# A change to a kernel

A Trainium2 kernel in raw Bass. Each change is traced through the code before it is run; then its result is given, and at the end why.

## The inputs

From the reference program:

~~~python
D_MODEL = 1024
BATCH = 1
SEQ = 1024
DEPTH = 1
DEC_BATCH = 8
DEC_SEQ = 4
PAST_LEN = 4096
PAGE_SIZE = 128
POOL_WINDOWS = (2, 4, 8, 16)
N_POOL_GROUPS = len(POOL_WINDOWS)
POOL_WIDTH = D_MODEL // 2
POOL_GROUP = POOL_WIDTH // N_POOL_GROUPS
POOL_HIST = max(POOL_WINDOWS) - 1
ATTN_GROUPS = ((128, 1), (512, 4), (2048, 16))
N_ATTN_GROUPS = len(ATTN_GROUPS)
HEAD_DIM = 64
HEADS_PER_GROUP = D_MODEL // 256
GROUP_WIDTH = HEADS_PER_GROUP * HEAD_DIM
ROPE_THETA = 10000.0
QB = 128
D_FF = 11 * D_MODEL // 4
CONV_W = 3
RMS_EPS = 1e-6
GATE_OFF = POOL_WIDTH + 3 * N_ATTN_GROUPS * GROUP_WIDTH
IN_WIDTH = GATE_OFF + 2 * D_MODEL
kernel_name = 'hybrid_pool_dilated_attn_convffn_step'
_drawn_inputs = setup_inputs
def setup_inputs(seed: int = 0) -> dict:
    key = jax.random.key(seed)
    ks = iter(jax.random.split(key, 32))
    def nrm(shape, scale):
        return scale * jax.random.normal(next(ks), shape, jnp.float32)
    wb = [min(w, PAST_LEN) for w, _ in ATTN_GROUPS]
    kvs = (DEPTH, DEC_BATCH)
    hd = (HEADS_PER_GROUP, HEAD_DIM)
    return {
        'x_prompt': nrm((BATCH, SEQ, D_MODEL), 1.0),
        'x_sample': nrm((DEC_BATCH, DEC_SEQ, D_MODEL), 1.0),
        'state_pool': nrm((DEPTH, DEC_BATCH, POOL_HIST, POOL_WIDTH), 1.0),
        'cache_k_w128': nrm(kvs + (wb[0],) + hd, 1.0),
        'cache_v_w128': nrm(kvs + (wb[0],) + hd, 1.0),
        'cache_k_w512': nrm(kvs + (wb[1],) + hd, 1.0),
        'cache_v_w512': nrm(kvs + (wb[1],) + hd, 1.0),
        'cache_k_w2048': nrm(kvs + (wb[2],) + hd, 1.0),
        'cache_v_w2048': nrm(kvs + (wb[2],) + hd, 1.0),
        'state_ffn_conv': nrm((DEPTH, DEC_BATCH, CONV_W - 1, 2 * D_FF), 1.0),
        'norm_mix_pre': 1.0 + nrm((DEPTH, D_MODEL), 0.05),
        'norm_mix_post': 1.0 + nrm((DEPTH, D_MODEL), 0.05),
        'norm_ffn_pre': 1.0 + nrm((DEPTH, D_MODEL), 0.05),
        'norm_ffn_post': 1.0 + nrm((DEPTH, D_MODEL), 0.05),
        'w_in': nrm((DEPTH, D_MODEL, IN_WIDTH), D_MODEL ** -0.5),
        'b_gate': nrm((DEPTH, 2 * D_MODEL), 0.1),
        'pool_w': nrm((DEPTH, N_POOL_GROUPS, POOL_GROUP, POOL_GROUP), POOL_GROUP ** -0.5),
        'pool_scale': 1.0 + nrm((DEPTH, POOL_WIDTH), 0.1),
        'w_branch_pool': nrm((DEPTH, POOL_WIDTH, D_MODEL), POOL_WIDTH ** -0.5),
        'w_branch_attn': nrm((DEPTH, GROUP_WIDTH, D_MODEL), GROUP_WIDTH ** -0.5),
        'w_out': nrm((DEPTH, D_MODEL, D_MODEL), D_MODEL ** -0.5),
        'ffn_w_up': nrm((DEPTH, D_MODEL, 2 * D_FF), D_MODEL ** -0.5),
        'ffn_conv_w': nrm((DEPTH, CONV_W, 2 * D_FF), CONV_W ** -0.5),
        'ffn_conv_b': nrm((DEPTH, 2 * D_FF), 0.02),
        'ffn_w_down': nrm((DEPTH, D_FF, D_MODEL), D_FF ** -0.5),
    }
def setup_inputs(seed=0):
    import zlib
    import numpy as np
    out = dict(_drawn_inputs(seed))
    spreads = {}
    factors = {'ffn_conv_b': 3.542}
    for name, (base, spread) in spreads.items():
        noise = np.random.default_rng([zlib.crc32(name.encode()), seed]).standard_normal(out[name].shape)
        drawn = base * np.exp(spread * noise) if base else spread * noise
        out[name] = __import__('jax').numpy.asarray(drawn.astype(out[name].dtype))
    for name, factor in factors.items():
        out[name] = (out[name] * factor).astype(out[name].dtype)
    return out
~~~

## The kernel

This version passes the check below. Parts that the changes do not touch are left out, as marked.

~~~python
from contextlib import ExitStack
import numpy as np
import concourse.bass as bass
from concourse import mybir
F32 = mybir.dt.float32
F32R = mybir.dt.float32r
ALU = mybir.AluOpType
ACT = mybir.ActivationFunctionType
AX_X = mybir.AxisListType.X
P = 128
D = 1024
KC = D // P
TP = 1024
NB, NT = 8, 4
TS = NB * NT
T = TP + TS
PAST = 4096
NH, DH = 4, 64
GW = NH * DH
# ... lines 20 to 26 left out
F = 2816
FC = F // P
SCALE = DH ** -0.5
EPS = 1e-6
NTILE = 9
LAST = T - P
OWN = P - TS
# ... lines 34 to 37 left out
NPAR_A, NPAR_B = 20 + 4 * FC, 4 * FC
# ... lines 39 to 49 left out
    both = np.concatenate([cos, -sin, sin], axis=1)
    rows = np.stack([first_token(g, u) + STRIDE[g] * np.arange(P) for g in range(NG) for u in range(NU)]
                    + [np.arange(LAST, T)])
# ... lines 53 to 66 left out
def build(nc, io):
    ctx = ExitStack()
    with ctx:
        def sem(name):
            return ctx.enter_context(nc.semaphore(name))
# ... lines 72 to 87 left out
        bgate, pscale, cb = cols[:, 0:16], cols[:, 16:20], cols[:, 20:20 + 2 * FC]
        taps = [cols[:, c:c + 2 * FC] for c in (NPAR_A, NPAR_A + 2 * FC, 20 + 2 * FC)]
# ... lines 90 to 94 left out
        prstd = sb("prstd", [P, 2, NTILE])
        PNAT = sb.end()
        pnat = sb("pnat", [HIST + TS, PW])
        sat = sb("sat", [TS, GW])
# ... lines 99 to 105 left out
        assert sb.end() == PNAT + 4 * D
# ... lines 107 to 120 left out
        xnat = sb("xnat", [P, NTILE, D])
# ... lines 122 to 138 left out
        xr = [sb(f"xr{s}", [P, D]) for s in range(4)]
        hn = [sb(f"hn{s}", [P, D]) for s in range(2)]
# ... lines 141 to 143 left out
        Y = X_END
# ... lines 145 to 171 left out
        gb = sb("gb", [P, D])
        junk = sb("junk", [P, D])
# ... lines 174 to 180 left out
        ba_stage = sb("ba_stage", [P, 2, D])
        ba_hi = sb("ba_hi", [P, 2, D], F32R)
        ba_lo = sb("ba_lo", [P, 2, D], F32R)
# ... lines 184 to 196 left out
        ptail = sb("ptail", [P, 4, HIST + TS])
# ... lines 198 to 211 left out
        attnT_hi = sb("attnT_hi", [P, 2, T], F32R)
        attnT_lo = sb("attnT_lo", [P, 2, T], F32R)
        wo_stage = [sb(f"wo_stage{k}", [P, D]) for k in range(4)]
        assert sb.end() <= Y
        sb = at(HT)
        wo_hi = sb("wo_hi", [P, KC, D], F32R)
        wo_lo = sb("wo_lo", [P, KC, D], F32R)
        assert sb.end() <= V
        mg_hi = [at(TW + 4 * KC * P * (3 + 2 * s))(f"mg_hi{s}", [P, KC, P], F32R) for s in range(2)]
        mg_lo = at(Z)("mg_lo", [P, KC, T], F32R)
        row = at(PNAT)("row", [P, D])
        sb = at(Z + 4 * KC * T)
        gpost = sb("gpost", [P, D])
        gb2 = sb("gb2", [P, D])
        h2_hi = at(Z)("h2_hi", [P, KC, T], F32R)
        h2_lo = at(Y)("h2_lo", [P, KC, T], F32R)
        CW_ = 2 + TP + NB * 6
        sb = at(HT)
        cext = [sb(f"cext{s}", [P, CW_]) for s in range(2)]
        cacc = [sb(f"cacc{s}", [P, T]) for s in range(2)]
        cgel = sb("cgel", [P, T])
        cact = [sb(f"cact{s}", [P, T]) for s in range(2)]
        chist = sb("chist", [P, 2, P])
        ctail = [sb(f"ctail{s}", [P, 2 + 2 * NB]) for s in range(2)]
        cnat = sb("cnat", [2 + 2 * NB, 2, P])
        sb0, sb1 = sb, at(Y)
        slots = list(enumerate((sb0, sb0, sb1, sb1)))
        wd_stage = [sb(f"wd_stage{s}", [P, D]) for s, sb in slots]
        wd_hi = [sb(f"wd_hi{s}", [P, D], F32R) for s, sb in slots]
        wd_lo = [sb(f"wd_lo{s}", [P, D], F32R) for s, sb in slots]
        as_stage = [sb(f"as_stage{s}", [P, 3 * P]) for s, sb in slots]
        as_hi = [sb(f"as_hi{s}", [P, 3 * P], F32R) for s, sb in slots]
# ... lines 244 to 250 stand in the diff
        PS = ctx.enter_context(nc.psum_tensor("PS", [P, 8, 512], F32))
        zs = nc.dram_tensor("zs", (NG, TS, QKV), F32, kind="Internal").ap()
        zv = nc.dram_tensor("zv", (NG - 1, TP, GW), F32, kind="Internal").ap()
        os_ = nc.dram_tensor("os", (NG, TP, OW), F32, kind="Internal").ap()
        ats = nc.dram_tensor("ats", (TS * NH, DH), F32, kind="Internal").ap()
        acts = nc.dram_tensor("acts", (F, T), F32, kind="Internal").ap()
        xp, xs = io["x_prompt"][0], io["x_sample"].rearrange("b t d -> (b t) d")
        w_in = io["w_in"][0].rearrange("(k p) n -> p k n", p=P)
        w_bp = io["w_branch_pool"][0].rearrange("(k p) n -> p k n", p=P)
        w_ba = io["w_branch_attn"][0].rearrange("(k p) n -> p k n", p=P)
        w_out = io["w_out"][0].rearrange("(k p) n -> p k n", p=P)
        w_up = io["ffn_w_up"][0].rearrange("(k p) n -> p k n", p=P)
        w_dn = io["ffn_w_down"][0].rearrange("(k p) n -> k p n", p=P)
        yp, ys = io["y_prompt"][0], io["y_sample"].rearrange("b t d -> (b t) d")
        caches = [(io[f"cache_k_w{w}"][0].rearrange("b w h d -> b w (h d)"),
                   io[f"cache_v_w{w}"][0].rearrange("b w h d -> b w (h d)")) for w, _ in WINDOWS]
        outs = {(n, g, s): io[f"{n}{WINDOWS[g][0]}_{s}"][0].rearrange("b w h d -> b w (h d)")
                for n in "kv" for g in range(NG) for s in "ps"}
        def rows_of(dram, g, u):
            if g == 0:
                return dram[u * P:u * P + P, :]
            if g == 1:
                return dram.rearrange("(n p r) c -> n r p c", p=P, r=4)[u % 2, u // 2]
            return dram.rearrange("(p r) c -> r p c", r=8)[u]
        def tokens(x, g, u, k):
            if u == NU:
                return x[:, k, LAST:T]
            t0, step = first_token(g, u), STRIDE[g]
            if step == 1:
                return x[:, k, t0:t0 + P]
            return x[:, k, t0:t0 + step * (P - 1) + 1:step]
        def stored(g, u):
# ... lines 283 to 296 left out
        def tile_of(n):
            return (TP, TS) if n == 8 else (n * P, P)
# ... lines 299 to 381 left out
        s_exp = sem("s_exp")
        s_pT_out = sem("s_pT_out")
        sv_in = [sem(f"sv_in{g}") for g in range(NG)]
        s_pv = sem("s_pv")
        s_oT = sem("s_oT")
        ats_out = sem("ats_out")
        wo_hi_done = sem("wo_hi_done")
        wo_lo_done = sem("wo_lo_done")
        mg_hi_done = sem("mg_hi_done")
        mg_done = sem("mg_done")
        o_mm = sem("o_mm")
        o_ss = sem("o_ss")
        o_rms = sem("o_rms")
        o_step = sem("o_step")
        o_x2 = sem("o_x2")
        chist_in = sem("chist_in")
        chist_t = sem("chist_t")
        cedge = sem("cedge")
        conv0 = [sem(f"conv0{s}") for s in range(2)]
        conv_step = sem("conv_step")
        conv_done = [sem(f"conv_done{s}") for s in range(2)]
        gelu_done = sem("gelu_done")
        act_ready = sem("act_ready")
        act_out = [sem(f"act_out{s}") for s in range(2)]
        ctail_done = sem("ctail_done")
        ctail_t = sem("ctail_t")
        cnat_done = sem("cnat_done")
        cnat_out = sem("cnat_out")
        wd_in = [sem(f"wd_in{s}") for s in range(4)]
        wd_hi_done = sem("wd_hi_done")
        wd_lo_done = sem("wd_lo_done")
        wd_used = sem("wd_used")
        f_mm = sem("f_mm")
# ... lines 415 to 421 stand in the diff
        NPAIR = PAIR_UP + FC
        N_STATE = 2 * NG + 1 + NB
        N_CACHE = 2 * NG * NB + 1
        block = ctx.enter_context(nc.Block())
        @block.sync
        def _(sp):
            def load_x(a):
                lo, hi = ((0, 2), (2, 4), (4, 8))[a]
                rows = xp[lo * P:hi * P].rearrange("(n p) d -> p n d", p=P)
                sp.dma_start(xnat[:, lo:hi, :], rows).then_inc(x_in[a], 16)
            def load_xr(n):
                if n >= 4:
                    sp.wait_ge(hn_ready[0], n - 3)
                if n < 8:
                    sp.dma_start(xr[n % 4][:, :], xp[n * P:n * P + P]).then_inc(xr_in[n % 4], 16)
                else:
                    sp.dma_start(xr[0][0:OWN, :], xp[LAST:TP]).then_inc(xr_in[0], 16)
                    sp.dma_start(xr[0][OWN:P, :], xs).then_inc(xr_in[0], 16)
            def load_qw(g, part, k):
                q, width = g * 16 + 8 * part + k, (GW, 2 * GW)[part]
                c0 = PW + g * QKV + (2 * GW, 0)[part]
                need(sp, qw_lo, q - 3)
                sp.dma_start(qw_stage[k % 4][:, 0:width], w_in[:, k, c0:c0 + width]).then_inc(qw_in[k % 4], 16)
            load_xr(0)
            load_xr(1)
            for k in range(4):
                load_qw(0, 0, k)
            load_xr(2)
            load_xr(3)
            for k in range(4, KC):
                load_qw(0, 0, k)
            load_xr(4)
            load_xr(5)
# ... lines 455 to 552 left out
            def load_ga(i):
                for a in range(2):
                    c0 = GATE + D + (2 * i + a) * P
# ... lines 556 to 577 left out
            sp.dma_start(xnat[0:TS, 8, :], xs).then_inc(x_in[2], 16)
# ... lines 579 to 582 left out
                load_tw(q + 1, 1, w_up[:, :, bass.ds(f * P + F, P)], KC)
            def load_history(f):
                sp.wait_ge(chist_t, f)
                sp.dma_start(chist[0:2 * NB, :, :], ch[:, bass.ds(f, 1)].rearrange("r o a p -> r (o a) p")).then_inc(chist_in, 16)
            load_up(0)
            sp.wait_ge(pool_set, 2)
            load_history(0)
            def shift(dst, src):
                sp.dma_start(dst, src).then_inc(cache_out, 16)
            with sp.Fori(0, NB) as b:
                for a, name in ((0, "k"), (1, "v")):
                    load_up(b * 2 + (a + 1))
                    load_history(b * 2 + (a + 1))
                    for g, (w, _) in enumerate(WINDOWS):
                        shift(outs[name, g, "s"][bass.ds(b, 1), 0:w - NT, :], caches[g][a][bass.ds(b, 1), NT:w, :])
            shift(io["pool_s"][0, :, 0:HIST - NT, :], io["state_pool"][0, :, NT:HIST, :])
            with sp.Fori(2 * NB, FC - 1) as f:
                load_up(f + 1)
                load_history(f + 1)
            def load_down(q):
                G, f = DOWN[q]
                slot, c0 = q % NWD, 3 * P * G
                wide = min(3 * P, T - c0)
                if q >= NWD:
                    sp.wait_ge(wd_lo_done, q - NWD + 1)
                if G == 0:
                    sp.wait_ge(act_out[f % 2], 16 * (f // 2 + 1))
                sp.dma_start(wd_stage[slot][:, :], w_dn[f]).then_inc(wd_in[slot], 16)
                sp.dma_start(as_stage[slot][:, 0:wide], acts[f * P:f * P + P, c0:c0 + wide]).then_inc(wd_in[slot], 16)
            load_down(0)
            load_down(1)
            for s in range(2):
                sp.wait_ge(tp_done[s], NPAIR)
# ... lines 616 to 625 stand in the diff
            for s in range(4):
                sp.wait_ge(vn_out[s], vn_stored(2, NU))
            sp.wait_ge(state_out, 16 * N_STATE)
            sp.wait_ge(cache_out, 16 * N_CACHE)
            sp.wait_ge(cnat_out, 32 * FC)
        @block.gpsimd
        def _(pool):
            pool.memset(eps[:, :], EPS).then_inc(pool_set, 1)
            def store_v(g, u):
                pool.wait_ge(v_ready, g * NTILE + u + 1)
                if u == NU:
                    pool.dma_start(zs[g, :, 2 * GW:QKV], vsm[OWN:P, :]).then_inc(zsm_out, 16)
                elif g == 0:
                    pool.dma_start(outs["v", 0, "p"][0], vr[u][:, :]).then_inc(v_out, 16)
                else:
                    pool.dma_start(zv[g - 1, u * P:u * P + P, :], vnat[u % 4][:, :]).then_inc(vn_out[u % 4], 16)
                    if g == 2 or u >= 4:
                        r0 = u * P if g == 2 else (u - 4) * P
                        pool.dma_start(outs["v", g, "p"][0, r0:r0 + P, :], vnat[u % 4][:, :]).then_inc(vn_out[u % 4], 16)
            def store_qk(g, j):
                pool.wait_ge(rope_done, g * NTILE + j + 1)
                if j == 0:
                    pool.dma_start(zs[g, :, 0:2 * GW], zr[0][OWN:P, :]).then_inc(zsm_out, 16)
                else:
                    pool.dma_start(keep_rows(outs["k", g, "p"][0], g, j - 1), zr[j % 3][:, GW:2 * GW]).then_inc(zr_out[j % 3], 16)
            def store_attn(g, u):
                n = g * NU + u
                pool.wait_ge(a_out, n + 1)
                pool.dma_start(rows_of(os_[g], g, u), ost[n % 4][:, :]).then_inc(ost_out[n % 4], 16)
            def sample_product(g, b):
                n = g * NB + b
                pool.wait_ge(sk_in[n % 2], 32 * (n // 2 + 1))
                k = kt[n % 2][:, 0:1, :].to_broadcast([P, NT, GW]) if g == 0 else kt[n % 2][:, :, :]
                pool.tensor_tensor(qb[n % 2][:, :, :], k, qb[n % 2][:, :, :], ALU.mult).then_inc(s_prod, 1)
# ... lines 660 to 666 left out
            for g in range(NG):
                for n in range(NTILE):
                    if g or n >= NU - 1:
                        store_v(g, n)
                    if g and n % 2 and n < NU:
                        beat(g - 1, 9 + n // 2)
                for j in range(NTILE):
                    beat(g, j)
            for j in range(9, 13):
                beat(NG - 1, j)
            def state(dst, src):
                pool.dma_start(dst, src).then_inc(state_out, 16)
            pool.wait_ge(zsm_out, 32 * NG)
            for g, (w, _) in enumerate(WINDOWS):
                for a, name in ((1, "k"), (2, "v")):
                    state(outs[name, g, "s"][:, w - NT:w, :],
                          zs[g, :, a * GW:(a + 1) * GW].rearrange("(b t) c -> b t c", t=NT))
            pool.wait_ge(p_nat, 1)
            state(io["pool_p"][0, 0], pnat[0:HIST, :])
            for b in range(NB):
                state(io["pool_s"][0, b, HIST - NT:HIST, :], pnat[HIST + NT * b:HIST + NT * (b + 1), :])
            pool.wait_ge(s_oT, 2)
            pool.dma_start(ats, oacc[:, :]).then_inc(ats_out, 16)
            pool.wait_ge(o_mm, 9 + 2)
            pool.memset(chist[:, :, :], 0.0).then_inc(pool_set, 1)
            with pool.Fori(0, FC // 2) as i:
                for s in range(2):
                    f = i * 2 + s
                    pool.wait_ge(act_ready, f + 1)
                    pool.dma_start(acts[bass.ds(f * P, P), :], cact[s][:, :]).then_inc(act_out[s], 16)
                    pool.wait_ge(cnat_done, f + 1)
                    cp = io["conv_p"][0, 0].rearrange("i (a f p) -> i f a p", a=2, p=P)
                    cs = io["conv_s"][0].rearrange("b i (a f p) -> (b i) f a p", a=2, p=P)
# ... lines 700 to 709 stand in the diff
                pe.nop().then_inc(s, n)
            for s in ht_turned:
                credit(s, 2)
            credit(s_pv, 3)
            credit(o_mm, 2)
            def turn_tile(u, tiles, n, s, bank):
                pe.wait_ge(hn_ready[u], n + 1)
                pe.wait_ge(ht_done[u], n + 1)
                for c in range(KC):
                    last = pe.transpose(PS[:, bank + c // 4, (c % 4) * P:(c % 4 + 1) * P],
                                        tiles[s][:, c * P:(c + 1) * P], ident[:, :])
                last.then_inc(ht_turned[u], 1)
            def v_slot(g, n):
                bank = n % 2
                if n >= 2:
                    pe.wait_ge(v_ready, g * NTILE + n - 1)
                else:
                    need(pe, rope_done, g * NTILE - 1 + n)
                if g == 0:
                    pe.wait_ge(ht_done[0], n + 1 + 2)
                for k in range(KC):
                    if n == 0:
                        pe.wait_ge(qw_lo, g * 16 + k + 1)
                    for i, (x, w) in enumerate(((hT_hi, wv_hi), (hT_hi, wv_lo), (hT_lo, wv_hi))):
                        last = pe.matmul(PS[:, bank, 0:GW], tokens(x, 0, n, k), w[:, k, :],
                                         start=(k == 0 and i == 0), stop=(k == KC - 1 and i == 2))
                last.then_inc(v_done, 1)
            def qk_slot(g, j):
                bank = (j + 1) % 2
                if j >= 2:
                    pe.wait_ge(rope_done, g * NTILE + j - 1)
                else:
                    pe.wait_ge(v_ready, g * NTILE + 8 + j)
# ... lines 743 to 761 left out
            def score_unit(g, u):
# ... lines 763 to 765 left out
                for h in range(NH):
                    c, hh = divmod(h, 2)
                    half = slice(hh * DH, hh * DH + DH)
# ... lines 769 to 828 left out
            def channels(pair, s, kc, x_hi, x_lo, free, copied, between=None, first=None):
                bank = 3 * s if first is None else first
                pe.wait_ge(tw_lo_done, pair * 2 + (s + 1 + 2))
# ... lines 832 to 879 left out
            for m in range(4):
                last = pe.transpose(PS[0:HIST + TS, 7, m * P:(m + 1) * P], ptail[:, m, :], ident[:, :])
# ... lines 882 to 915 left out
            def turn_sample():
                pe.wait_ge(s_rows_in, 16 * (NG * NH + 2 * NT * NH + 1))
                pe.wait_ge(c_lo, 4 + 1)
                for c in range(2):
                    last = pe.transpose(PS[:, 7, c * TS:(c + 1) * TS], sat[:, c * P:(c + 1) * P], ident[0:TS, 0:TS])
# ... lines 921 to 947 left out
            def out_tile(n):
                t0, rows = tile_of(n)
# ... lines 950 to 962 left out
            def turn_out(n):
                rows, bank = tile_of(n)[1], 6 if n == 8 else 4 + 2 * (n % 2)
# ... lines 965 to 992 left out
                last.then_inc(tp_done[0], 1)
            def up(f, first=False):
                if first:
                    up_first()
                pe.wait_ge(chist_in, f * 16 + 16)
                pe.wait_ge(cedge, f)
                for a in range(2):
                    last = pe.transpose(PS[:, 6, a * P:(a + 1) * P], chist[:, a, :], ident[:, :])
                last.then_inc(chist_t, 1)
                if not first:
                    channels(f + PAIR_UP, 0, KC, h2_hi, h2_lo, conv0[0], f, first=3)
                if not first:
                    turn_tails(f - 1)
                channels(f + PAIR_UP, 1, KC, h2_hi, h2_lo, conv0[1], f, first=0)
            up(0, True)
            up(1)
            with pe.Fori(2, FC) as f:
                up(f)
            turn_tails(FC - 1)
            pe.wait_ge(conv0[0], FC)
            pe.wait_ge(conv0[1], FC)
            pe.wait_ge(cnat_done, FC)
            for G in range(3):
                tiles = [(3 * G + x, (3 * G + x) % 4, x * P) for x in range(3)]
                def part(f, n, pair, t0):
                    slot, rows = (G * FC + f) % NWD, tile_of(n)[1]
                    for j, (x, w) in enumerate(((as_hi, wd_hi), (as_hi, wd_lo), (as_lo, wd_hi))):
                        for b in range(2):
                            mm = pe.matmul(PS[0:rows, 2 * pair + b, :], x[slot][:, t0:t0 + rows], w[slot][:, b * 512:(b + 1) * 512],
                                           start=(f == 0 and j == 0), stop=(f == FC - 1 and j == 2))
                    return mm
                for f in range(FC - LATE):
                    pe.wait_ge(wd_lo_done, G * FC + f + 1)
                    for n, pair, t0 in tiles:
                        if f == 0 and n >= 4:
                            pe.wait_ge(f_free, n - 3)
                        mm = part(f, n, pair, t0)
                    mm.then_inc(wd_used, 1)
                for n, pair, t0 in tiles:
                    for f in range(FC - LATE, FC):
                        pe.wait_ge(wd_lo_done, G * FC + f + 1)
                        mm = part(f, n, pair, t0)
                        if n % 3 == 2:
                            mm.then_inc(wd_used, 1)
                        elif f == FC - 1:
                            mm.then_inc(f_mm, 1)
        @block.scalar
        def _(act):
            def credit(s, n):
                act.nop().then_inc(s, n)
            credit(ss_done, 1)
            credit(sig_done, 1)
            def split_turned(u, n):
                t0, c0 = (TP, OWN) if n == 8 else (n * P, 0)
                bank = 2 + 2 * u + 2 * (n % 2)
                act.wait_ge(ht_turned[u], n + 1 + 2)
                act.activation(hT_hi[:, :, t0:t0 + P - c0],
                               PS[:, bank:bank + 2, :].rearrange("p b (c t) -> p (b c) t", t=P)[:, :, c0:P],
                               ACT.Copy).then_inc(ht_hi[u], 1)
            act.dma_start(ident[:, :], io["c_ident"]).then_inc(ident_in, 16)
            act.dma_start(gb[:, :], io["norm_mix_pre"][0].partition_broadcast(P)).then_inc(gain_in, 16)
            for dst, src in ((mask[:, :], io["c_mask"].rearrange("p b k -> p (b k)")), (smask[:, :], io["c_smask"]), (count[:, :, :], io["c_count"]),
                             (par_a[0:16, :], io["b_gate"][0].rearrange("(j p) -> j p", p=P)),
                             (par_a[16:20, :], io["pool_scale"][0].rearrange("(j p) -> j p", p=P)),
                             (par_a[20:20 + 2 * FC, :], io["ffn_conv_b"][0].rearrange("(j p) -> j p", p=P)),
                             (par_a[20 + 2 * FC:NPAR_A, :], io["ffn_conv_w"][0, 2].rearrange("(j p) -> j p", p=P)),
                             (par_b[:, :], io["ffn_conv_w"][0, 0:2].rearrange("a (j p) -> (a j) p", p=P))):
                act.dma_start(dst, src).then_inc(const_in, 16)
            def square(n):
                act.wait_ge(xr_in[n % 4], 16 * (n // 4 + 1 + (n == 8)))
                act.wait_ge(ss_done, n + 1)
                act.activation(junk[:, :], xr[n % 4][:, :], ACT.Square, accum_out=ss[:, 0, n:n + 1]).then_inc(ss_done, 1)
                act.wait_ge(ss_done, n + 2)
                act.activation(rms[:, 0, n:n + 1], ss[:, 0, n:n + 1], ACT.Sqrt, bias=eps[:, 0:1], scale=1.0 / D)\
                   .then_inc(rms_done[0], 1)
            def split_qw(g, part, k):
                width, dst = ((GW, wv_hi), (2 * GW, wqk_hi))[part]
                act.wait_ge(qw_in[k % 4], g * 64 + 16 * (2 * part + k // 4 + 1))
                if k == 0:
                    need(act, (v_done, qk_done)[part], g * NTILE)
                act.activation(dst[:, k, :], qw_stage[k % 4][:, 0:width], ACT.Copy).then_inc(qw_hi, 1)
# ... lines 1074 to 1132 left out
            def split_tw(pair, s, kc):
                act.wait_ge(tw_in[s], pair * 16 + 16)
                act.wait_ge(tp_done[s], pair)
                act.activation(tw_hi[s][:, 0:kc, :], tw_stage[s][:, 0:kc, :], ACT.Copy).then_inc(tw_hi_done, 1)
            def pool_ext(m):
# ... lines 1138 to 1143 left out
                act.activation(pext[:, 16 + 2 * BW:16 + TP], PS[:, 3 * s + 2, 0:BW - TS], ACT.Copy)
                act.activation(pext[:, 16 + TP:EW].rearrange("p (b t) -> p b t", t=20)[:, :, 16:20],
                               PS[:, 3 * s + 2, BW - TS:BW].rearrange("p (b t) -> p b t", t=NT), ACT.Copy)
                act.activation(pext[:, 16 + TP:EW].rearrange("p (b t) -> p b t", t=20)[:, :, 1:16],
                               PS[:, 6, m * P:m * P + NB * HIST].rearrange("p (b t) -> p b t", t=HIST), ACT.Copy)
                act.activation(ptail[:, m, :], PS[:, 3 * s + 2, BW - TS - HIST:BW], ACT.Copy).then_inc(p_ext, 1)
# ... lines 1150 to 1198 left out
            act.activation(pnat[:, :], PS[0:HIST + TS, 7, :], ACT.Copy).then_inc(p_nat, 1)
# ... lines 1200 to 1237 left out
            act.activation(attnT_hi[:, :, TP:T], PS[:, 7, 0:2 * TS].rearrange("p (c t) -> p c t", c=2), ACT.Copy).then_inc(c_hi, 1)
# ... lines 1239 to 1244 left out
            def split_merged(n):
                t0, rows = tile_of(n)
                act.wait_ge(o_mm, n + 1)
                act.activation(mg_hi[n % 2][:, :, 0:rows], merged[:, :, t0:t0 + rows], ACT.Copy).then_inc(mg_hi_done, 1)
            def post_norm(n):
                rows = tile_of(n)[1]
# ... lines 1251 to 1255 left out
                act.activation(row[0:rows, :], PS[0:rows, 2 * (n % 2):2 * (n % 2) + 2, :].rearrange("p b n -> p (b n)"), ACT.Square,
                               accum_out=pss[0:rows, 0, n:n + 1]).then_inc(o_ss, 1)
                act.wait_ge(o_ss, n + 1)
                act.activation(prms[0:rows, 0, n:n + 1], pss[0:rows, 0, n:n + 1], ACT.Sqrt, bias=eps[0:rows, 0:1],
                               scale=1.0 / D).then_inc(o_rms, 1)
            def pre_norm(n):
                rows = tile_of(n)[1]
                act.wait_ge(o_x2, n + 1 + 2)
                act.activation(row[0:rows, :], xnat[0:rows, n, :], ACT.Square, accum_out=ss[0:rows, 1, n:n + 1]).then_inc(ss_done, 1)
                act.wait_ge(ss_done, n + 1 + 10)
                act.activation(rms[0:rows, 1, n:n + 1], ss[0:rows, 1, n:n + 1], ACT.Sqrt, bias=eps[0:rows, 0:1],
                               scale=1.0 / D).then_inc(rms_done[1], 1)
            def out_turned(n):
                t0, rows = tile_of(n)
# ... lines 1270 to 1293 left out
            def split_down(q):
# ... lines 1295 to 1297 left out
                if q >= NWD:
                    act.wait_ge(wd_used, q - NWD + 1)
                act.activation(wd_hi[slot][:, :], wd_stage[slot][:, :], ACT.Copy)
                act.activation(as_hi[slot][:, 0:wide], as_stage[slot][:, 0:wide], ACT.Copy).then_inc(wd_hi_done, 1)
            def up(f, last):
                for a in range(2):
# ... lines 1304 to 1312 left out
                    act.activation(cext[a][:, 2 + 2 * BW:2 + TP], PS[:, bank + 2, 0:BW - TS], ACT.Copy)
                    act.activation(cext[a][:, 2 + TP:CW_].rearrange("p (b t) -> p b t", t=6)[:, :, 2:6],
                                   PS[:, bank + 2, BW - TS:BW].rearrange("p (b t) -> p b t", t=NT), ACT.Copy)
                    act.activation(ctail[a][:, 0:2], PS[:, bank + 2, BW - TS - 2:BW - TS], ACT.Copy)
                    act.activation(ctail[a][:, 2:2 + 2 * NB].rearrange("p (b t) -> p b t", t=2),
                                   PS[:, bank + 2, BW - TS:BW].rearrange("p (b t) -> p b t", t=NT)[:, :, 2:4], ACT.Copy)\
# ... lines 1319 to 1321 left out
                    act.activation(cacc[a][:, :], PS[:, bank:bank + 3, 0:BW], ACT.Identity,
                                   scale=taps[2][:, bass.ds(f + a * FC, 1)], bias=cb[:, bass.ds(f + a * FC, 1)])\
# ... lines 1324 to 1332 left out
            with act.Fori(1, FC - 1) as f:
                up(f, False)
            up(FC - 1, True)
            for G in range(3):
                for q in range(G * FC + 2, min((G + 1) * FC + 2, len(DOWN))):
                    split_down(q)
                for x in range(3):
                    n = 3 * G + x
                    pair = n % 4
                    if x < 2:
                        act.wait_ge(f_mm, 2 * G + x + 1)
                    else:
                        act.wait_ge(wd_used, (G + 1) * FC)
                    rows = tile_of(n)[1]
                    act.activation(fjunk[0:rows, :], PS[0:rows, 2 * pair:2 * pair + 2, :].rearrange("p b n -> p (b n)"), ACT.Square,
                                   accum_out=pss[0:rows, 1, n:n + 1]).then_inc(o_ss, 1)
                    act.wait_ge(o_ss, 9 + n + 1)
                    act.activation(prms[0:rows, 1, n:n + 1], pss[0:rows, 1, n:n + 1], ACT.Sqrt, bias=eps[0:rows, 0:1],
                                   scale=1.0 / D).then_inc(o_rms, 1)
        @block.vector
        def _(dve):
# ... lines 1354 to 1362 left out
            def reciprocals(u, part, lo, hi):
                dve.wait_ge(rms_done[u], part)
                dve.reciprocal(rstd[:, u, lo:hi], rms[:, u, lo:hi]).then_inc(rstd_done[u], 1)
                dve.wait_ge(rstd_done[u], part)
            def scale(u, n, tiles, gain):
                dve.wait_ge(ht_turned[u], n + 1)
                dve.scalar_tensor_tensor(tiles[n % 2][:, :], xr[n % 4][:, :] if u == 0 else xnat[:, n, :], rstd[:, u, n:n + 1], gain[:, :],
                                         ALU.mult, ALU.mult).then_inc(hn_ready[u], 1)
# ... lines 1371 to 1380 left out
            def low_qw(g, part, k):
                width, hi, lo = ((GW, wv_hi, wv_lo), (2 * GW, wqk_hi, wqk_lo))[part]
                dve.wait_ge(qw_hi, g * 16 + 8 * part + k + 1)
                dve.tensor_tensor(lo[:, k, :], qw_stage[k % 4][:, 0:width], hi[:, k, :].bitcast(F32),
                                  ALU.subtract).then_inc(qw_lo, 1)
            def rotate(g, j):
# ... lines 1387 to 1397 left out
                dve.tensor_tensor(rt1[:, :].rearrange("p (h c) -> p h c", c=32), z.rearrange("p (h c) -> p h c", c=32),
                                  rope[:, row:row + 1, 0:32].to_broadcast([P, 16, 32]), ALU.mult).then_inc(rope_part, 1)
                halves = z.rearrange("p (h a c) -> p h a c", a=2, c=32)
                rot = rt2[:, :].rearrange("p (h a c) -> p h a c", a=2, c=32)
                for a in range(2):
                    dve.tensor_tensor(rot[:, :, a, :], halves[:, :, 1 - a, :],
                                      rope[:, row:row + 1, 32 + 32 * a:64 + 32 * a].to_broadcast([P, 8, 32]),
                                      ALU.mult).then_inc(rope_part, 1)
                dve.wait_ge(rope_part, 3 * (slot + 1))
                dve.tensor_tensor(zr[j % 3][:, :], rt1[:, :], rt2[:, :], ALU.add).then_inc(rope_done, 1)
            def maxima(g, u):
# ... lines 1409 to 1415 left out
                add = mask[:, 2 * P:3 * P] if g == 2 else mask[:, lo:2 * P]
                for h in range(NH):
                    c, hh = divmod(h, 2)
                    last = dve.tensor_tensor_reduce(Pm[:, h, lo:2 * P], PS[:, 3 + hh, 2 * c * P + lo:2 * (c + 1) * P], add,
                                                    1.0, -3.0e38, ALU.add, ALU.max, ost[n % 4][:, GW + h:GW + h + 1])
# ... lines 1421 to 1423 left out
                dve.tensor_scalar(negm[:, :], ost[n % 4][:, GW:GW + NH], -SCALE, None, ALU.mult).then_inc(a_negm, 1)
# ... lines 1425 to 1435 left out
            def sample_scores(g, b):
                n = g * NB + b
                dve.wait_ge(s_prod, n + 1)
                dve.tensor_reduce(sct[:, g, b * (NT * NH):(b + 1) * (NT * NH)],
                                  qb[n % 2][:, :, :].rearrange("p t (h d) -> p (t h) d", d=DH), AX_X, ALU.add)\
# ... lines 1441 to 1470 left out
            def low_tw(pair, s, kc):
                dve.wait_ge(tw_hi_done, pair * 2 + (s + 1))
# ... lines 1473 to 1502 left out
            def pool_tile(m):
# ... lines 1504 to 1506 left out
                while w < POOLS[m]:
                    dst = bufs[0]
                    step(dve.tensor_tensor(dst[:, 2 * w - 1:EW], src[:, 2 * w - 1:EW], src[:, w - 1:EW - w], ALU.add))
                    src, bufs, w = dst, bufs[::-1], 2 * w
                step(dve.tensor_tensor(src[:, 16:32], src[:, 16:32], count[:, m, :], ALU.mult))
                low_tw(*((1, 0, KC), (1, 1, KC), (PAIR_GP, 0, KC), (PAIR_GP, 1, 4))[m])
                step(dve.scalar_tensor_tensor(zp[:, 0:TP], src[:, 16:16 + TP], 1.0 / w, pext[:, 16:16 + TP],
                                              ALU.mult, ALU.subtract))
                tail = [x[:, 16 + TP:EW].rearrange("p (b t) -> p b t", t=20)[:, :, 16:20] for x in (src, pext)]
                dve.scalar_tensor_tensor(zp[:, TP:T].rearrange("p (b t) -> p b t", t=NT), tail[0], 1.0 / w, tail[1],
                                         ALU.mult, ALU.subtract).then_inc(p_zp, 1)
# ... lines 1518 to 1520 left out
            def pool_scaled(m):
                bank = (3, 0, 3, 3)[m]
                dve.wait_ge(p_out_hi, m + 1)
                dve.scalar_tensor_tensor(poolT_lo[:, m, :].rearrange("p (b t) -> p b t", b=NBLK),
                                         PS[:, bank:bank + 3, 0:BW], pscale[:, m:m + 1],
                                         poolT_hi[:, m, :].rearrange("p (b t) -> p b t", b=NBLK).bitcast(F32),
                                         ALU.mult, ALU.subtract).then_inc(p_out_lo, 1)
# ... lines 1528 to 1533 left out
            sstep(dve.tensor_tensor(sq[:, 0:NT, :], snew[:, :, 0, :], srow[:, 0, 0:1, :].to_broadcast([P, NT, DH]), ALU.mult))
            sstep(dve.tensor_tensor(sq[:, NT:NT + 2, :], srow[:, 1:3, 1, :], srow[:, 1:3, 0, :], ALU.mult))
            sstep(dve.tensor_reduce(S_[:, NG * P:NK], sq[:, :, :], AX_X, ALU.add))
            sstep(dve.tensor_tensor(S_[:, NG * P:NG * P + NT], S_[:, NG * P:NG * P + NT], smask[:, P:P + NT], ALU.add))
            dve.wait_ge(s_turned, 1)
            sstep(dve.tensor_tensor(S_[:, 0:P], PS[:, 7, 0:P], smask[:, 0:P], ALU.add))
            sstep(dve.tensor_copy(S_[:, P:NG * P], PS[:, 7, P:NG * P]))
            sstep(dve.tensor_reduce(smx[:, :], S_[:, :], AX_X, ALU.max))
            dve.tensor_scalar(snm[:, :], smx[:, :], -SCALE, None, ALU.mult).then_inc(s_negm, 1)
            dve.wait_ge(s_exp, 1)
            sstep(dve.reciprocal(srd[:, :], sden[:, :]))
            sstep(dve.tensor_scalar(oacc[:, :], snew[:, 0, 1, :], P_[:, NG * P:NG * P + 1], None, ALU.mult))
            for n in range(1, NT + 2):
                v = snew[:, n, 1, :] if n < NT else srow[:, n - NT + 1, 2, :]
                sstep(dve.scalar_tensor_tensor(oacc[:, :], v, P_[:, NG * P + n:NG * P + n + 1], oacc[:, :], ALU.mult, ALU.add))
# ... lines 1549 to 1554 left out
            def gated(j, last):
# ... lines 1556 to 1560 left out
                dve.tensor_tensor(merged[:, bass.ds(j, 1), :].rearrange("p a (b t) -> p (a b) t", b=NBLK), PS[:, 3:6, 0:BW],
                                  sg[:, :].rearrange("p (b t) -> p b t", b=NBLK), ALU.mult).then_inc(merge_done, 1)
            NSTEP = 10
            def combine(n):
# ... lines 1565 to 1576 left out
                step(dve.tensor_tensor(cwt[:, :, :], ce[:, :, :], den, ALU.mult))
                step(dve.tensor_tensor(ctot[:, :], cwt[:, 0, :], cwt[:, 1, :], ALU.add))
                step(dve.tensor_tensor(ctot[:, :], ctot[:, :], cwt[:, 2, :], ALU.add))
                step(dve.reciprocal(ctot[:, :], ctot[:, :]))
                step(dve.tensor_tensor(cwt[:, :, :], ce[:, :, :], ctot[:, :].unsqueeze(1).to_broadcast([P, NG, NH]), ALU.mult))
                for g in range(NG):
                    part = dve.tensor_tensor(cnum[:, g, :].rearrange("p (h d) -> p h d", d=DH),
                                             ct[:, g, 0:GW].rearrange("p (h d) -> p h d", d=DH),
                                             cwt[:, g, :].unsqueeze(2).to_broadcast([P, NH, DH]), ALU.mult)
                step(part)
                step(dve.tensor_tensor(cnum[:, 0, :], cnum[:, 0, :], cnum[:, 1, :], ALU.add))
                step(dve.tensor_tensor(cnum[:, 0, :], cnum[:, 0, :], cnum[:, 2, :], ALU.add))
# ... lines 1589 to 1599 left out
            sstep(dve.tensor_tensor(oT[:, :], PS[0:DH, 6, P:2 * P], oT[:, :], ALU.add))
            dve.tensor_tensor(oT[:, :], PS[0:DH, 6, 2 * P:3 * P], oT[:, :], ALU.add).then_inc(s_oT, 1)
# ... lines 1602 to 1606 left out
            def gated_attn(j):
# ... lines 1608 to 1610 left out
                dve.tensor_tensor(g[:, :].rearrange("p (b t) -> p b t", b=NBLK), PS[:, bank:bank + 3, 0:BW],
                                  g[:, :].rearrange("p (b t) -> p b t", b=NBLK), ALU.mult).then_inc(ba_used, 1)
                dve.wait_ge(ba_used, j + 1)
                dve.tensor_tensor(merged[:, j, :], merged[:, j, :], g[:, :], ALU.add).then_inc(sum_done, 1)
# ... lines 1615 to 1619 left out
            sstep(dve.tensor_tensor(oacc[:, :], PS[:, 6, NG * P:NG * P + DH], oacc[:, :], ALU.add))
            dve.tensor_scalar(oacc[:, :], oacc[:, :], srd[:, 0:1], None, ALU.mult).then_inc(s_oT, 1)
# ... lines 1622 to 1629 left out
            dve.tensor_tensor(attnT_lo[:, :, TP:T], PS[:, 7, 0:2 * TS].rearrange("p (c t) -> p c t", c=2),
# ... lines 1631 to 1651 left out
            def low_merged(n):
                t0, rows = tile_of(n)
# ... lines 1654 to 1656 left out
            def residual(n):
                rows = tile_of(n)[1]
                dve.wait_ge(o_rms, n + 1)
                dve.reciprocal(prstd[0:rows, 0, n:n + 1], prms[0:rows, 0, n:n + 1]).then_inc(o_step, 1)
                dve.wait_ge(o_step, n * 2 + 1)
                dve.scalar_tensor_tensor(row[0:rows, :], PS[0:rows, 2 * (n % 2):2 * (n % 2) + 2, :].rearrange("p b n -> p (b n)"),
                                         prstd[0:rows, 0, n:n + 1], gpost[0:rows, :], ALU.mult, ALU.mult).then_inc(o_step, 1)
                dve.wait_ge(o_step, n * 2 + 2)
                dve.tensor_tensor(xnat[0:rows, n, :], xnat[0:rows, n, :], row[0:rows, :], ALU.add).then_inc(o_x2, 1)
            def renorm(n):
                rows = tile_of(n)[1]
# ... lines 1668 to 1670 left out
                dve.scalar_tensor_tensor(row[0:rows, :], xnat[0:rows, n, :], rstd[0:rows, 1, n:n + 1], gb2[0:rows, :],
                                         ALU.mult, ALU.mult).then_inc(hn_ready[1], 1)
            def out_turned(n):
                t0, rows = tile_of(n)
# ... lines 1675 to 1706 left out
            def conv(f, last):
                for a in range(2):
# ... lines 1709 to 1718 left out
                        edge.then_inc(cedge, 1)
                        dve.wait_ge(cedge, f + 1)
                    dve.wait_ge(conv0[a], f + 1)
                    if a == 0:
                        dve.wait_ge(gelu_done, f)
                    for j, (tap, lag) in enumerate(((1, 1), (0, 0))):
                        w = taps[tap][:, bass.ds(f + a * FC, 1)]
                        dve.scalar_tensor_tensor(acc[:, 0:TP], e[:, lag:lag + TP], w, acc[:, 0:TP], ALU.mult, ALU.add)
                        ins = dve.scalar_tensor_tensor(samples(acc[:, TP:T], NT), samples(e[:, 2 + TP:CW_], 6)[:, :, lag:lag + NT],
                                                       w, samples(acc[:, TP:T], NT), ALU.mult, ALU.add)
                        if j == 0:
                            ins.then_inc(conv_step, 1)
                            dve.wait_ge(conv_step, f * 2 + (a + 1))
                        else:
                            ins.then_inc(conv_done[a], 1)
            def up(i, s, last=False):
                f = i * 2 + s
                conv(f, last)
                dve.wait_ge(gelu_done, f + 1)
                dve.wait_ge(conv_done[1], f + 1)
                dve.wait_ge(act_out[s], i * 16)
                dve.tensor_tensor(cact[s][:, :], cgel[:, :], cacc[1][:, :], ALU.mult).then_inc(act_ready, 1)
            up(0, 0)
            up(0, 1)
            with dve.Fori(1, FC // 2 - 1) as i:
                up(i, 0)
                up(i, 1)
            up(FC // 2 - 1, 0)
            up(FC // 2 - 1, 1, True)
            dve.wait_ge(gain_in, 64)
            for G in range(3):
                for q in range(G * FC + 2, min((G + 1) * FC + 2, len(DOWN))):
                    low_down(q)
# ... lines 1752 to 1766 stand in the diff
        _OUT += [(f"{_n}{_w}_p", (1, 1, min(_w, TP), NH, DH)), (f"{_n}{_w}_s", (1, NB, _w, NH, DH))]
_OUT += [("conv_p", (1, 1, 2, 2 * F)), ("conv_s", (1, NB, 2, 2 * F))]
def kernel(**inputs):
    import concourse.bacc as bacc
    from concourse.bass_utils import run_bass_kernel_spmd
    nc = bacc.Bacc("TRN2", target_bir_lowering=False, num_devices=1)
    arrays = {name: np.ascontiguousarray(a) for name, a in {**inputs, **constants()}.items()}
    io = {name: nc.dram_tensor(f"in_{name}", a.shape, mybir.dt.from_np(a.dtype), kind="ExternalInput").ap()
          for name, a in arrays.items()}
    io.update({name: nc.dram_tensor(f"out_{name}", shape, F32, kind="ExternalOutput").ap() for name, shape in _OUT})
    build(nc, io)
    r = run_bass_kernel_spmd(nc, [{f"in_{name}": a for name, a in arrays.items()}], core_ids=[0])
    return tuple(r.results[0][f"out_{name}"] for name, _ in _OUT)
~~~

## The check

Each version is built for the chip and then run in the instruction-level simulator with its race detector on. The run must end, and the outputs must be finite and agree with the reference within bounds. A version can fail by a data race, a semaphore race, a deadlock, NaN or inf, wrong values, a read of memory that it has not written, or a refusal by the build. The simulator fills memory that was never written with NaN and refuses most reads of bytes that still belong to an earlier tile.

## Change 1, to the kernel above

~~~diff
--- before.py
+++ after.py
@@ -244,7 +244,7 @@
         as_lo = [sb(f"as_lo{s}", [P, 3 * P], F32R) for s, sb in slots]
         gfin = sb1("gfin", [P, D])
         fjunk = sb1("fjunk", [P, D])
-        ytmp = [sb1(f"ytmp{s}", [P, D]) for s in range(2)]
+        ytmp = [sb1(f"ytmp{s}", [P, D]) for s in range(3)]
         assert sb0.end() <= V
         NWD, LATE = 4, 2
         DOWN = [(G, f) for G in range(3) for f in range(FC)]
@@ -415,7 +415,7 @@
         f_step = sem("f_step")
         f_free = sem("f_free")
         y_ready = sem("y_ready")
-        y_out = [sem(f"y_out{s}") for s in range(2)]
+        y_out = [sem(f"y_out{s}") for s in range(3)]
         state_out = sem("state_out")
         cache_out = sem("cache_out")
         PAIR_GP, PAIR_GA, PAIR_UP = 2, 10, 14
@@ -616,10 +616,19 @@
             load_down(2)
             load_down(3)
             sp.dma_start(gfin[:, :], io["norm_ffn_post"][0].partition_broadcast(P)).then_inc(gain_in, 16)
+            def store_y(n):
+                sp.wait_ge(y_ready, n + 1)
+                dst, part = (ys, slice(0, TS)) if n == 8 else (yp[n * P:n * P + P], slice(0, P))
+                sp.dma_start(dst, ytmp[n % 3][part, :]).then_inc(y_out[n % 3], 16)
             for q in range(NWD, len(DOWN)):
                 load_down(q)
-            for s in range(2):
-                sp.wait_ge(y_out[s], 16 * (5 if s == 0 else 4))
+                if q % FC == 8 and q > FC:
+                    for x in range(3):
+                        store_y(3 * (q // FC - 1) + x)
+            for n in range(6, NTILE):
+                store_y(n)
+            for s in range(3):
+                sp.wait_ge(y_out[s], 16 * 3)
             for s in range(3):
                 sp.wait_ge(zr_out[s], zr_stored(2 * NTILE + 6 + s))
             sp.wait_ge(v_out, 16)
@@ -700,10 +709,6 @@
                     pool.dma_start(cp[:, bass.ds(f, 1)].rearrange("r o a p -> r (o a) p"), cnat[0:2, :, :]).then_inc(cnat_out, 16)
                     pool.dma_start(cs[:, bass.ds(f, 1)].rearrange("r o a p -> r (o a) p"), cnat[2:2 + 2 * NB, :, :])\
                         .then_inc(cnat_out, 16)
-            for n in range(NTILE):
-                pool.wait_ge(y_ready, n + 1)
-                dst, part = (ys, slice(0, TS)) if n == 8 else (yp[n * P:n * P + P], slice(0, P))
-                pool.dma_start(dst, ytmp[n % 2][part, :]).then_inc(y_out[n % 2], 16)
         @block.tensor
         def _(pe):
             def credit(s, n):
@@ -1752,15 +1757,18 @@
                 for x in range(3):
                     n = 3 * G + x
                     pair = n % 4
+                    rows = tile_of(n)[1]
+                    dve.wait_ge(o_ss, 9 + n + 1)
+                    if G:
+                        dve.wait_ge(y_out[x], 16 * G)
+                    dve.tensor_tensor(ytmp[x][0:rows, :], PS[0:rows, 2 * pair:2 * pair + 2, :].rearrange("p b n -> p (b n)"),
+                                      gfin[0:rows, :], ALU.mult).then_inc(f_free, 1)
                     dve.wait_ge(o_rms, 9 + n + 1)
-                    rows = tile_of(n)[1]
                     dve.reciprocal(prstd[0:rows, 1, n:n + 1], prms[0:rows, 1, n:n + 1]).then_inc(f_step, 1)
                     dve.wait_ge(f_step, n + 1)
-                    dve.wait_ge(y_out[n % 2], 16 * (n // 2))
-                    dve.scalar_tensor_tensor(ytmp[n % 2][0:rows, :], PS[0:rows, 2 * pair:2 * pair + 2, :].rearrange("p b n -> p (b n)"),
-                                             prstd[0:rows, 1, n:n + 1], gfin[0:rows, :], ALU.mult, ALU.mult).then_inc(f_free, 1)
                     dve.wait_ge(f_free, n + 1)
-                    dve.tensor_tensor(ytmp[n % 2][0:rows, :], ytmp[n % 2][0:rows, :], xnat[0:rows, n, :], ALU.add).then_inc(y_ready, 1)
+                    dve.scalar_tensor_tensor(ytmp[x][0:rows, :], ytmp[x][0:rows, :], prstd[0:rows, 1, n:n + 1], xnat[0:rows, n, :],
+                                             ALU.mult, ALU.add).then_inc(y_ready, 1)
 _OUT = [("y_prompt", (1, TP, D)), ("y_sample", (NB, NT, D)), ("pool_p", (1, 1, HIST, PW)), ("pool_s", (1, NB, HIST, PW))]
 for _w, _ in WINDOWS:
     for _n in "kv":
~~~

### Trace

1. The diff, hunk by hunk.
   - `ytmp` goes from two to three `[P, D]` tiles in `sb1`: 4096 more bytes per partition.
   - `y_out` goes from two to three semaphores.
   - On the sync queue: new `store_y(n)`, called after `load_down(q)` when `q % FC == 8 and q > FC`, and for n = 6..8 at the end. Final waits become 48 on each of three semaphores.
   - On the gpsimd queue: the store loop (waits on `y_ready`, increments of `y_out`) is removed.
   - On the vector queue: the PSUM read becomes `tensor_tensor(ytmp[x], PS, gfin)` behind `o_ss`, and carries `f_free`. The reciprocal follows, then one in-place `scalar_tensor_tensor` with `prstd` and `xnat`, carrying `y_ready`.

2. Space and aliasing of the third tile. `sb1` starts at Y. Slots 2 and 3 take 6 x 4096 + 6 x 1536 = 33792 bytes, exactly the size of `h2_lo`, which also sits at Y. Then `gfin`, `fjunk` and two `ytmp` tiles ended at Y + 50176; now the end is Y + 54272. The total of the map cannot be formed, since the region offsets are in left-out lines. Could the added bytes hold something live? The first write to `ytmp[2]` is at n = 2, after all up-projection matmuls, the convolution and 24 `low_down` calls on the same engine. What is still needed then is `xnat`, the statistics, `eps`, and the down-projection tiles. Y is `X_END`, and `xnat`, `prstd` and `pnat` are declared ahead of it. The slot 0 and 1 tiles lie from HT up to an assert at V. Nothing printed puts a live tile above Y + 50176.

3. Does `store_y` on the sync queue create a cycle? FC = 22, so the condition is met at q = 30 and q = 52. `load_down(30)` waits `wd_lo_done >= 27`, i.e. `low_down(26)`. The vector engine runs q = 2..23 for G = 0, then the outputs n = 0, 1, 2, then q = 24 onward. So reaching 27 already implies those outputs were issued, and `store_y(0..2)` waiting for `y_ready` 1, 2, 3 needs no later load. At q = 52 the wait is 49; the vector engine runs 24..45, then outputs 3..5, then 46 onward, so 48 comes after the outputs. The last three stores follow `load_down(65)`, and outputs 6..8 need nothing beyond q = 65.

4. The opposite direction: the vector engine waits `y_out[x] >= 16 * G`. At G = 1 it needs `store_y(0..2)`, issued right after `load_down(30)`. The vector engine sits after `low_down(45)`, whose load comes later on the sync queue than those stores, so they are issued. At G = 2 it needs 32, from `store_y(3..5)` after `load_down(52)`, before `load_down(65)`. Neither wait depends on something behind it.

5. Counts. `ytmp[n % 3]` and `ytmp[x]` with n = 3G + x agree. Each `y_out[s]` gets n = s, 3 + s, 6 + s: 48, the final wait. Could two stores in flight mix on one semaphore? The store of 3 + x waits for `y_ready`, which follows the vector wait for 16 on that same semaphore. So one transfer per semaphore is in flight, as the Trainium skill asks (a DMA's full 16 is needed, one semaphore per in-flight slot).

6. PSUM ordering. The scalar engine squares the pair `2 * pair` with `.then_inc(o_ss, 1)`. `o_ss` had 9 from the post-norm, so n waits for 10 + n, the increment of that very Square. The vector read of that pair therefore starts after the scalar read completes. Scalar's next Square is on another pair: for n = 0, 1, 2 banks 0-1, 2-3, 4-5, so no shared bank. The Trainium skill says any two engines on one bank and quadrant collide, reads against reads included, which makes this wait the one that matters.

7. Release of PSUM to the tensor engine. `f_free` now fires earlier, on the `tensor_tensor`. Is it too early? It is the last PSUM read of tile n by the vector engine, and the scalar read precedes it by step 6; the later instructions touch only SBUF. The tensor engine waits `f_free >= n - 3` for n >= 4: n = 4 waits 1 (tile 0, pair 0), n = 5 waits 2, n = 8 waits 5 (tile 4, pair 0). n = 3 uses banks 6-7, which G = 0 leaves alone. All release counts match the tile that used the pair.

8. Read-after-write on the vector queue. The Trainium skill warns that a following vector op can read stale output without a semaphore. `tensor_tensor` writes `ytmp[x]` and increments `f_free`; `dve.wait_ge(f_free, n + 1)` stands before the `scalar_tensor_tensor`. `prstd` is written with `f_step`, waited at n + 1. `prms` is covered by `o_rms` at 10 + n. The in-place output is elementwise at identical addresses.

9. Operands. The first op has one PSUM input and `gfin` in SBUF, below the limit of one PSUM input. The second has `ytmp` and `xnat`, both starting at partition 0, so no two-quadrant pair. For n = 8, rows = 32 on all operands, and the store takes `slice(0, TS)`. The sync queue's transfer is plain F32 to F32, so hardware descriptors suffice.

10. `gfin` before its first read: `dve.wait_ge(gain_in, 64)` stays ahead of the G loop, and the `gfin` load still precedes `load_down(4)` onward on the sync queue. `ytmp` is fully written for its rows before being read.

11. The removed gpsimd loop: its `y_ready` waits guarded only its own stores. No other gpsimd work followed them. `cnat_out` is still awaited by sync at the end.

12. Arithmetic: (PS * gfin) * prstd + xnat against (PS * prstd * gfin) + xnat, the same up to fp32 rounding.

13. Weighing: no fault appears on the printed lines. The riskiest new access is the early PSUM read, closed by `dve.wait_ge(o_ss, 9 + n + 1)`; the reuse of `ytmp[x]` is closed by `dve.wait_ge(y_out[x], 16 * G)`. What remains open is the unseen space above Y + 50176 and the semaphore total. The forecast is a pass.

Verdict before the run: it passes the check (chance of passing: 88 in 100).

### Result

The version passed the check.

## Why change 1 passed

A near version failed with a data race:

~~~text
PsumBankConflict: PSUM bank conflict (core 0): Activation READ(PS) and the earlier DVE READ(PS) both use PSUM bank 0, partitions 0-31, and nothing orders them: the earlier instruction is DVE instruction #1095 and engine Activation is only synchronized with DVE instructions through #1090.
Prior Instruction I-10544 : DVE TensorTensor wait:S[f_mm]>=1 out=[dt.float32@ytmp0_222_set:[[1024, 128], [1, 1024]]] in=[dt.float32@PS_set:[[4096, 128], [1, 1024]], dt.float32@gfin_220_set:[[1024, 128], [1, 1024]]] op=AluOpType.mult  update:S[f_free]++1
[cut]
~~~

From that version to this one:

~~~diff
--- before.py
+++ after.py
@@ -1032,5 +1032,4 @@
                         if f == 0 and n >= 4:
                             pe.wait_ge(f_free, n - 3)
-                            pe.wait_ge(o_ss, 9 + n - 3)
                         mm = part(f, n, pair, t0)
                     mm.then_inc(wd_used, 1)
@@ -1760,8 +1759,5 @@
                     pair = n % 4
                     rows = tile_of(n)[1]
-                    if x < 2:
-                        dve.wait_ge(f_mm, 2 * G + x + 1)
-                    else:
-                        dve.wait_ge(wd_used, (G + 1) * FC)
+                    dve.wait_ge(o_ss, 9 + n + 1)
                     if G:
                         dve.wait_ge(y_out[x], 16 * G)
~~~

The vulnerable place is the new vector read of the PSUM pair. Before the change the vector engine read that pair only after `dve.wait_ge(o_rms, 9 + n + 1)`, so behind the scalar engine's Square of the same pair. The change moves the read ahead of that wait, and `dve.wait_ge(o_ss, 9 + n + 1)` replaces the protection. `o_ss` stands at 9 after the nine post-norm tiles, so tile n needs 10 + n, reached by the increment on that tile's own Square.

The near version waited `dve.wait_ge(f_mm, 2 * G + x + 1)` instead for x < 2, and `dve.wait_ge(wd_used, (G + 1) * FC)` for x = 2, the same conditions the scalar engine uses before its Square. The message shows it: the DVE TensorTensor `I-10544`, `wait:S[f_mm]>=1`, output `ytmp0`, against an Activation READ of PS in bank 0, partitions 0-31, with nothing ordering them. The Activation is likely the Square of tile 0, pair 0; its id is cut.

The deciding rule is in both the message and the Trainium skill's PSUM page: two engines on one bank and quadrant must be ordered, reads against reads included. The page reports measured errors for the ScalarE-read with VectorE-read pair on trn2, though this kernel on a chip is not run.

The same wait makes `f_free` a safe release for the tensor engine: the increment comes from an instruction that already follows the Square.

The trace in hindsight. The forecast was right. Step 6 decided it: it names the Square's `o_ss` increment, the count 10 + n, and the read-against-read collision that the near version then showed. Step 7 adds that `f_free` follows both reads; its counts recompute (n = 4 waits 1, n = 8 waits 5). Steps 3 and 4 recompute: q = 30 waits 27, q = 52 waits 49.

Step 2 rested on left-out lines for the memory map, and step 13 left the space above Y + 50176 and the semaphore total open. The pass settles both for the build and the simulator.

To carry over. When a PSUM read is moved ahead of the wait that ordered it behind another engine's read of the same bank, check that its new wait is on that other read's completion, not merely on the matmul that fed both.
